# A change to a kernel

A Trainium2 kernel in Tile. Each change is traced through the code before it is run; then its result is given, and at the end why.

## The inputs

From the reference program:

~~~python
D_MODEL = 2048
BATCH = 1
SEQ = 256
DEPTH = 2
GRID_W = 64
CTX_LEN = 256
HD = 64
H_A = 8
D_A = H_A * HD
H_B = 12
HKV_B = 4
D_B = H_B * HD
KV_B = HKV_B * HD
H_C = 6
NOPE_C = 128
ROPE_DIM = 64
QK_C = NOPE_C + ROPE_DIM
V_C = 128
D_C = H_C * V_C
Q_LORA = 768
KV_LORA = 512
D_MIX = D_A + D_B + D_C
N_IN = 3 * D_A + D_B + 2 * KV_B + Q_LORA + KV_LORA + ROPE_DIM + D_MIX
NA_ROWS = 8
NA_COLS = 16
SW_WINDOW = 128
SW_BLOCK = 128
Q_BLOCK = 128
ROPE_BASE = 10000.0
ADA_SCALE = 0.5
EPS = 1e-6
NEG_INF = -1e30
DEPTH_2 = 1
MEM_LEN = 256
SG_CHUNK = 128
SG_GROUPS = 8
SG_WIDTH = D_MODEL // 2
SG_GROUP_DIM = SG_WIDTH // SG_GROUPS
GLA_HEADS = 4
GLA_DK = D_MODEL // 2
GLA_DV = D_MODEL
GLA_HEAD_K = GLA_DK // GLA_HEADS
GLA_HEAD_V = GLA_DV // GLA_HEADS
GLA_GATE_RANK = 16
GLA_TAU = 16.0
GLA_CHUNK = 64
GLA_LOG_DECAY_MIN = -1.0
XA_HEADS = 4
XA_HEAD_DIM = 128
XA_WIDTH = XA_HEADS * XA_HEAD_DIM
D_FF = 5632
CONV_WIDTH = 3
_drawn_inputs = setup_inputs
def setup_inputs(seed=0):
    out = dict(first_inputs(seed))
    for name, value in second_inputs(seed + 1).items():
        if name != "x":
            out[name + "_2"] = value
    return out
def setup_inputs(seed=0):
    import zlib
    import numpy as np
    out = dict(_drawn_inputs(seed))
    spreads = {}
    factors = {'norm_w': 8.0,
     'b_ada': 8.0,
     'qn_a': 8.0,
     'kn_a': 8.0,
     'rpb_a': 8.0,
     'qn_b': 8.0,
     'kn_b': 8.0,
     'sink_b': 8.0,
     'qa_norm': 8.0,
     'kva_norm': 8.0,
     'w_qb': 2.855,
     'qn_c': 8.0,
     'kn_c': 8.0,
     'sg_ln_b_2': 64.0,
     'ffn_conv_b_2': 31.608,
     'pre_norm_mix_2': 7.51,
     'sg_ln_g_2': 8.0,
     'sg_b_2': 8.0,
     'gla_w_gate2_2': 8.0,
     'gla_b_gate_2': 24.45,
     'gla_norm_g_2': 8.0,
     'post_norm_mix_2': 8.0,
     'pre_norm_xa_2': 8.0,
     'mem_norm_g_2': 8.0,
     'post_norm_xa_2': 8.0,
     'pre_norm_ffn_2': 8.0,
     'post_norm_ffn_2': 8.0}
    for name, (base, spread) in spreads.items():
        noise = np.random.default_rng([zlib.crc32(name.encode()), seed]).standard_normal(out[name].shape)
        drawn = base * np.exp(spread * noise) if base else spread * noise
        out[name] = __import__('jax').numpy.asarray(drawn.astype(out[name].dtype))
    for name, factor in factors.items():
        out[name] = (out[name] * factor).astype(out[name].dtype)
    return out
~~~

## The kernel

This version passes the check below. Parts that the changes do not touch are left out, as marked.

~~~python
import math
from contextlib import ExitStack
import numpy as np
import concourse.bass as bass
import concourse.tile as tile
from concourse import mybir
from concourse._compat import with_exitstack
from concourse.masks import make_identity
F32 = mybir.dt.float32
F32R = mybir.dt.float32r
AF = mybir.ActivationFunctionType
# ... lines 12 to 18 stand in the diff
EPS = 1e-6
NEG = -1e30
N_IN = 6208
# ... lines 22 to 26 left out
for _l in range(2):
# ... lines 28 to 30 left out
    _vt(f"gate{_l}", 16)
# ... lines 32 to 53 left out
def constants():
# ... lines 55 to 60 left out
    st = np.clip(qc - 8, 0, 48)
    put("amask", np.where((kc[None] >= st[:, None]) & (kc[None] < st[:, None] + 16), 0.0, NEG))
# ... lines 63 to 72 left out
    same = p[:, None] // 64 == p[None] // 64
# ... lines 74 to 77 left out
_N512 = lambda n, first=0: [[(first + 512 * j, 512)] for j in range(n)]
CHUNKS = {
# ... lines 80 to 96 left out
def packed(name, w):
    rows, chunks = CHUNKS[name]
    out = []
    for ch in chunks:
        x = np.concatenate([w[:, c:c + n] for c, n in ch], axis=1)
        out.append(x.reshape(rows // 256, 2, 128, -1).transpose(0, 2, 1, 3).ravel())
    return np.concatenate(out)
def packed_ada(w):
    x = w[0].reshape(16, 128, 3, D)
    out = [x[:, :, :2, 128 * k0:128 * (k0 + n)].ravel() for k0, n in PARTS]
    for l, a, b in ((0, 2, 3), (1, 0, 2), (1, 2, 3)):
        out.append(w[l][:, a * D:b * D].reshape(4, 512, -1, 128).transpose(0, 2, 3, 1).ravel())
    return np.concatenate(out)
class Weights:
    def __init__(self, ap, name):
        self.ap, self.at, o = ap, {}, 0
        rows, chunks = CHUNKS[name]
        for ch in chunks:
            self.at[tuple(ch)] = o
            o += rows * sum(n for _, n in ch)
    def block(self, k0, pieces):
        n = sum(m for _, m in pieces)
        return n, bass.AP(tensor=self.ap.tensor, offset=self.ap.offset + self.at[tuple(pieces)] + k0 * 128 * n,
                          ap=[[2 * n, 128], [n, 2], [1, n]])
class Act:
    def __init__(self, T, n, make):
        self.T, self.n, self.make, self.per, self.units = T, n, make, 512 // T, []
        self.limit, self.ahead = -(-n // self.per), 1
    def need(self, u):
        while len(self.units) < min(u + 1, self.limit):
            self.units.append(self.make(len(self.units)))
    def part(self, kt, which):
        u = kt // self.per
        self.need(u + self.ahead)
        o = kt % self.per * self.T
        return self.units[u][which][:, o:o + self.T]
    def tok(self, kt, col):
        return tuple(self.part(kt, w)[:, col * 128:col * 128 + 128] for w in (0, 1))
class Pair:
    def __init__(self, a, b):
# ... lines 137 to 154 stand in the diff
        self.sm = ctx.enter_context(tc.tile_pool(name="small", bufs=8))
        self.ps = ctx.enter_context(tc.tile_pool(name="psum", bufs=1, space=bass.MemoryType.PSUM))
# ... lines 157 to 175 left out
    def name(self, n):
        self.nu += 1
        return f"{n}_{self.nu}"
# ... lines 179 to 182 left out
    def B(self, name, tag=None, bufs=2, cols=512, dt=F32):
        return self.bp.tile([128, cols], dt, name=self.name(name), tag=tag or name, bufs=bufs)
    def psum(self, tag, name="p"):
        return self.ps.tile([128, 512], F32, name=self.name(f"{name}{tag}"), tag=tag,
                            bufs={"d": 4, "s": 2, "t": 1, "o": 1}[tag])
    def small(self, n=16):
        return self.sm.tile([128, 16], F32, name=self.name("sm"), tag="s", bufs=40)[:, :n]
# ... lines 190 to 226 stand in the diff
    def rstd(self, ss, n, count):
        nc = self.nc
# ... lines 229 to 232 left out
    def copy(self, out, in_, scale=None):
        nc = self.nc
        self.alt = (self.alt + 1) % 6
        if self.alt:
            if scale is None:
                nc.scalar.activation(out, in_, AF.Copy)
            elif isinstance(scale, float):
# ... lines 240 to 249 left out
    def halves(self, src, new=None):
        hi, lo = (new or self.U)("hi", dt=F32R), (new or self.U)("lo", dt=F32R)
# ... lines 252 to 256 left out
    def weights(self, w, k0, pieces):
        nc = self.nc
        raw = self.str.tile([128, 2, 512], F32, name=self.name("raw"), tag="raw", bufs=3)
# ... lines 260 to 262 left out
        for j in range(2):
            hi = self.str.tile([128, 512], F32R, name=self.name("hi"), tag="hi", bufs=4)
            lo = self.str.tile([128, 512], F32R, name=self.name("lo"), tag="lo", bufs=4)
            self.split(hi[:, :n], lo[:, :n], raw[:, j, :n])
            out.append((hi, lo))
        return out
    def dense(self, act, kts, w, pieces, cols, evac, what="d", skip={}):
# ... lines 270 to 272 left out
        for i in range(0, len(kts), 2):
            ks = kts[i:i + 2]
            wt = self.weights(w, ks[0], pieces)
            for (hi, lo), kt in zip(wt, ks):
                first, last = kt == kts[0], kt == kts[-1]
                for t in cols:
                    xh, xl = act.tok(kt, t)
                    a = slice(skip.get(t, 0), n)
# ... lines 281 to 287 stand in the diff
        nc = self.nc
        T, per, nk = act.T, act.per, act.n
        nt = sum(p[1] for p in pieces) // 128
        banks = [self.psum("d", what) for _ in range(-(-nt // per))]
        for k0 in range(0, nk, 2):
            for j, (hi, lo) in enumerate(self.weights(w, k0, pieces)):
                kt = k0 + j
                xh, xl = act.part(kt, 0), act.part(kt, 1)
                for c in range(nt):
                    s = slice(c * 128, c * 128 + 128)
                    p = banks[c // per][:, c % per * T:c % per * T + T]
                    nc.tensor.matmul(p, lhsT=hi[:, s], rhs=xh, start=kt == 0 and c % per == 0, stop=False,
# ... lines 300 to 306 stand in the diff
        ss, out = self.small(len(tiles)), self.small(1)
        for i, t in enumerate(tiles):
# ... lines 309 to 314 left out
    def unit(self, T, ks, src, gain=None, rb=None, shift=None, new=None):
        nc = self.nc
        n = len(ks) * T
        pt = self.psum("s", "tr")
        for j, kt in enumerate(ks):
            for t in range(T // 128):
                o = j * T + t * 128
                nc.tensor.transpose(pt[:, o:o + 128], src(kt, t), self.ident)
        if gain is None:
            return self.halves(pt[:, :n], new)
        h = self.temp("h")
        for j, kt in enumerate(ks):
            for s in range(T // 256):
                a = slice(j * T + s * 256, j * T + s * 256 + 256)
# ... lines 329 to 335 left out
        return self.halves(h[:, :n], new)
# ... lines 337 to 345 left out
    def normT(self, X, gain, shift=None, ss=None, now=False):
        T = 128 * len(X)
        per = 512 // T
        rb = []
        def row():
            r = [self.rstd(ss[t] if ss else self.sumsq(X[t]), 1, D) for t in range(len(X))]
            rb.append(self.rows(r, self.temp("rb", tag="rb", bufs=2)))
        def make(u):
            if not rb:
                row()
            return self.unit(T, [u * per + i for i in range(per)],
                             lambda kt, t: X[t][kt // 4][:, kt % 4 * 128:kt % 4 * 128 + 128], gain, rb[0], shift)
        if now:
            row()
        return Act(T, NKT, make)
    def scores(self, qk, nk, mask=None, sink=None):
# ... lines 362 to 374 left out
        P = self.temp("P", tag="P", bufs=3)
# ... lines 376 to 389 left out
    def PT(self, nk):
        return [self.temp("PT", tag="PT", bufs=5) for _ in range(nk // 256)]
# ... lines 392 to 401 left out
class Block1(K):
    def silu_c(self):
        nc = self.nc
        self.cv = self.B("cv", bufs=1, cols=32).rearrange("p (s k) -> p s k", s=2)
# ... lines 406 to 413 left out
    def ada_tile(self, l):
        if l not in self.adaT:
            self.adaT[l] = self.B(f"adaT{l}", bufs=1, cols=96).rearrange("p (b s k) -> p b s k", b=3, s=2)
# ... lines 417 to 425 left out
    def ada_pe(self, k0, n, cst, done):
# ... lines 427 to 429 left out
        st = {}
        def step(kt):
            if kt == 0:
                st[0] = self.psum("o", "ada")
            acc = st[0]
# ... lines 435 to 439 left out
            else:
                raws = [self.temp("raw", tag="PT", bufs=5) for _ in range(2)]
# ... lines 442 to 447 left out
        def end():
            sb = self.temp("ada")
            nc.scalar.activation(sb[:, :W], st[0][:, :W], AF.Copy)
# ... lines 451 to 459 left out
            done()
        return [lambda kt=kt: step(kt) for kt in range(NKT)] + [end]
    def ada_steps(self, l, b0, nb, streams):
        nc = self.nc
        w, ns, n = self.a["w_ada"], len(streams), 16 * nb
        st = {}
        at0 = w.offset + ((0 if l == 0 else 16) + (0 if l == 0 else 16 * b0)) * D * 128 + 2 * D * D
        def step(q, i):
            if q == i == 0:
                st["p"] = self.B("adaP", bufs=1, cols=256)[:, :ns * n * 4].rearrange("p (s k q) -> p s k q", s=ns, q=4)
            if i == 0:
                for s in streams:
                    st[s] = self.B("cb")
# ... lines 473 to 483 left out
        def end():
# ... lines 485 to 493 left out
    def gate(self, l, s, n):
        nc = self.nc
        t = self.adaT[l]
        pt = self.psum("t", "gate")
        for j in range(4):
            nc.tensor.matmul(pt[:, 128 * j:128 * j + 128],
                             lhsT=t[:, 2, s, 4 * n + j:4 * n + j + 1].to_broadcast([128, 128]),
                             rhs=self.ident, start=True, stop=True, skip_group_check=True)
        g = self.N("G")
        self.copy(g, pt)
        return g
    def rope_tables(self, l):
        nc = self.nc
        self.rt = {}
        vb = self.a["vb64"]
# ... lines 509 to 554 left out
        return self.B(name, tag="N", bufs=8)
    def stacked(self, src, cols, scales, outs, pars, low=None, back=False):
# ... lines 557 to 567 left out
        half = lambda x: slice(64 * x, 64 * x + 64)
# ... lines 569 to 587 left out
        nc.scalar.activation(hi, x, AF.Identity, scale=sc)
        nc.vector.scalar_tensor_tensor(lo, x, sc, hi.bitcast(F32), op0=OP.mult, op1=OP.subtract)
# ... lines 590 to 607 left out
    def layer(self, l, h, hl, hcols, qcols, x_get, x_put):
# ... lines 609 to 612 left out
        T = 128 * len(qcols)
        per = 512 // T
# ... lines 615 to 617 left out
        def Y(ct):
            if ct // per not in Yu:
                Yu[ct // per] = self.U("Y")
            return Yu[ct // per][:, ct % per * T:ct % per * T + T]
        def to_nat(key):
            def f(t, ps, o=0):
                x = N[key, t] = self.N(key)
                self.copy(x[:, o:o + ps.shape[-1]], ps)
            return f
        def to_va(t, ps):
            V["va", t] = self.U("va")
            self.copy(V["va", t], ps)
        def vb_part(t, ps):
            if ("vb", t // 2) not in V:
                V["vb", t // 2] = self.U("vb")
            self.copy(V["vb", t // 2][:, t % 2 * 256:t % 2 * 256 + 256], ps)
        def cq_part(o):
            def f(t, ps):
                x = self.B("cqx", bufs=4, cols=256) if o == 0 else self.N("cq")
                self.copy(x[:, :ps.shape[-1]], ps)
                N.setdefault(("cq", t), []).append(x[:, :ps.shape[-1]])
            return f
        def ckv_part(o):
            def f(t, ps):
                n = min(512 - o, ps.shape[-1])
                if ("ckv", t) not in N:
                    N["ckv", t] = [self.N("ckv")]
                self.copy(N["ckv", t][0][:, o:o + n], ps[:, :n])
                if n < ps.shape[-1]:
                    N["kpe", t] = self.B("kpe", bufs=4, cols=64)
                    self.copy(N["kpe", t], ps[:, n:])
            return f
        def multi(*fs):
            def f(t, ps):
                o = 0
                for n, g in fs:
                    g(t, ps[:, o:o + n])
                    o += n
# ... lines 656 to 665 left out
        def q_stack(g, key, m, i, cols, scales):
            def go():
                for hd in (2 * m, 2 * m + 1):
                    if T == 512 or hd % 2 == 0:
                        u = self.U("q", dt=F32R)
                    Q[g, hd] = u[:, 512 - T:] if hd % 2 else u[:, :T]
# ... lines 672 to 681 left out
        def norm_b(key, t, nq, nk):
            x = N[key, t]
            xv = normed(x, nq + nk)
            if t < 2:
                o = N[key, t] = self.N("ro")
                ov = o.rearrange("p (n d) -> p n d", n=8)
                if nq:
                    self.rope(ov[:, :nq], xv[:, :nq], "qb", t)
                if nk:
                    self.rope(ov[:, nq:nq + nk], xv[:, nq:], "kb", t)
        gq, gk = self.gains[l, "qb"], self.v(f"kn_b{l}")
        q_sc, k_sc = ([0.125, gq] if both else [0.125]), [None, gk]
        def stages(fs):
            for f in fs:
                self.push(f)
        def attend(job, makes, ms):
            for i, m in enumerate(ms):
                if i + 1 < len(ms):
                    stages(makes[i + 1])
                queue(job, [m])
        lora, kpr, kss = {}, {}, {}
        def lora_norm(seg, cols, gname):
            src = {}
            n = sum(x.shape[-1] for x in N[seg, cols[0]])
            def norm(t):
                xs = N.pop((seg, t))
# ... lines 708 to 717 left out
        def proc_kpe():
            def go(t):
                x = N.pop(("kpe", t))
                kss[t] = self.B("kss", bufs=4, cols=1)
                nc.scalar.activation(self.temp("sq")[:, :64], x, AF.Square, accum_out=kss[t])
                kpr[t] = self.B("kpr", bufs=4, cols=64)
# ... lines 724 to 730 left out
        def job_ab(g, m, s):
            k0, nk, kts = keys(s)
            PTs, P, Hs = {}, {}, {}
            def load(hd, q):
                H = Hs[hd, q] = self.B("H", bufs=4, cols=256)
                Hv = H.rearrange("p (a b) -> p a b", a=4)
                rp = a["rp"]
                for r in range(2):
                    base = ((l * 8 + hd) * 15 + 7 - (2 * q + r)) * 128
                    nc.sync.dma_start(Hv[64 * r:64 * r + 64], bass.AP(tensor=rp.tensor, offset=rp.offset + base,
                                                                      ap=[[1, 64], [128, 4], [1, 64]]))
                nc.gpsimd.tensor_tensor(Hv, Hv, self.c("amask")[:, None, :].to_broadcast([128, 4, 64]), op=OP.add)
            def first(hd, q):
                t = 2 * s + q
                kw = {}
                if (hd, q) in Hs:
                    kw["mask"] = (0, Hs[hd, q])
                if g == "b":
                    kw["sink"] = (self.sink[:, hd:hd + 1], self.nsink[:, hd:hd + 1])
                    if s == 0:
                        kw["mask"] = (128, self.c("bm0")) if t == 0 else (0, self.c("bm1"))
                kv = hd // 3 if g == "b" else hd
                r = slice(kv % 2 * 64, kv % 2 * 64 + 64)
                x, ks = Q[g, hd][:, t * 128:t * 128 + 128], slice(k0, k0 + nk)
                P[hd, q] = self.scores([(x, KK[g, kv][:, ks]), (x[r], KL[g, kv // 2][r, ks])], nk, **kw)
            def second(hd, q):
                if q == 0:
                    PTs[hd] = self.PT(nk)
                self.turn(P.pop((hd, q)), nk, PTs[hd], q)
            def val(hd, kt):
                if g == "a":
                    return V["va", kt][:, hd * 64:hd * 64 + 64]
                o = kt % 2 * 256 + hd // 3 * 64
                return V["vb", kt // 2][:, o:o + 64]
            def end():
# ... lines 766 to 770 left out
                else:
                    self.copy(y, po)
# ... lines 773 to 781 stand in the diff
            st, P = {}, {}
            def first(q):
                tt = slice((2 * s + q) * 128, (2 * s + q) * 128 + 128)
                ks = slice(k0, k0 + nk)
                r = slice(po, po + 64)
                x, y, z = ([p[:, tt] for p in Q["c", hd]], [p[:, ks] for p in KK["c", hd]], Q["cr", hd][:, tt])
                P[q] = self.scores([(x[0], y[0]), *([(x[0], y[1]), (x[1], y[0])] if len(x) == 2 else []),
                                    (z, KK["cr", hd][:, ks]), (z[r], KL["cr", j][r, ks])], nk)
            def second(q):
                if q == 0:
                    st[0] = self.PT(nk)
                self.turn(P.pop(q), nk, st[0], q)
            def end():
                vs = [V[kt // 2, j][:, kt % 2 * 256 + hd % 2 * 128:kt % 2 * 256 + hd % 2 * 128 + 128] for kt in kts]
                p = self.values([(0, st[0], vs)], nk)
                ct = 10 + hd
# ... lines 798 to 805 stand in the diff
                    u = ct0 // per + i
                    if u * per >= 10:
                        Zu[u] = self.U("Z")
                        nc.scalar.activation(Zu[u], p, AF.Silu)
                        continue
# ... lines 811 to 814 left out
            self.side_rate = self.rates["z"]
            self.denseT(hl, w_in, [(4160 + 128 * ct0, 512)], evac, what=f"L{l}z")
        def dn(pieces, cols, evac, what, skip={}):
            self.side_rate = self.rates[what]
            self.dense(h if cols == hcols else hl, KTS, w_in, pieces, cols, evac, what=f"L{l}{what}", skip=skip)
        def queue(job, ms):
            for m in ms:
                for s in streams:
                    job(m, s)
# ... lines 824 to 826 left out
        def group_a():
            makes = []
            for m in range(4):
                q = q_stack("a", f"a{m // 2}", m, m % 2 * 2, qcols, a_sc[0])
                makes.append([q, k_stack("a", f"a{m // 2}", m, 4 + m % 2 * 2, a_sc[1])])
# ... lines 832 to 837 left out
        if both:
            self.first_products(h, w_in, [([(1024, 512)], to_va, lambda t: V["va", t]),
# ... lines 840 to 843 left out
            dn([(2560, 512)], hcols, multi((256, vb_part), (256, cq_part(0))), "vb")
# ... lines 845 to 852 left out
            dn([(3072, 512)], hcols, cq_part(256), "cq")
            lora_norm("cq", qcols, "qa_norm")
            dn([(3584, 288)], hcols, ckv_part(0), "ckv")
            dn([(3872, 288)], hcols, ckv_part(288), "ckv")
            lora_norm("ckv", hcols, "kva_norm")
# ... lines 858 to 861 left out
        else:
            dn([(2816, 256)], qcols, cq_part(0), "cq")
            dn([(1024, 512)], hcols, to_va, "va")
# ... lines 865 to 867 left out
            dn([(2304, 512)], hcols, multi((256, to_nat("kb")), (256, vb_part)), "kb")
            self.urge([lambda t=t: norm_b("kb", t, 0, 4) for t in hcols])
            dn([(3584, 288)], hcols, ckv_part(0), "ckv")
            dn([(3872, 288)], hcols, ckv_part(288), "ckv")
            lora_norm("ckv", hcols, "kva_norm")
            proc_kpe()
            self.urge([k_stack("b", "kb", i, 2 * i, k_sc) for i in range(2)])
            for i in range(2):
                dn([(1536 + 384 * i, 384)], qcols, to_nat(f"qb{i}"), "qb")
                makes = [[q_stack("b", f"qb{i}", 3 * i + k, 2 * k, qcols, q_sc)] for k in range(3)]
                self.urge([lambda t=t, i=i: norm_b(f"qb{i}", t, 6, 0) for t in qcols], makes[0])
                attend(jb, makes, range(3 * i, 3 * i + 3))
            dn([(3072, 512)], qcols, cq_part(256), "cq")
            lora_norm("cq", qcols, "qa_norm")
# ... lines 882 to 889 left out
        def r_stack(kind, j, src, cols, scales):
            def go():
                if kind == "q":
                    u = [self.U("q", dt=F32R) for _ in range(T // 256)]
                    outs, low = [u[0][:, :T], u[-1][:, 512 - T:]], None
                    Q["cr", 2 * j], Q["cr", 2 * j + 1] = outs
                else:
                    outs, low = [self.U("k", dt=F32R) for _ in range(2)], self.U("kl", dt=F32R)
# ... lines 898 to 903 left out
        def c_q(j):
            self.dense(lora["cq"], list(range(6)), wq, [(384 * j, 384)], qcols, to_nat("qc"), what=f"L{l}qc")
            src = {}
            xs = {t: N.pop(("qc", t)) for t in qcols}
# ... lines 908 to 921 left out
        def c_k(j):
# ... lines 923 to 930 left out
            self.dense(lora["ckv"], list(range(4)), wk, [(512 * j, 512)], hcols, evac, what=f"L{l}kc")
            src = {}
            xs = {t: N.pop(("kc", t)) for t in hcols}
# ... lines 934 to 938 left out
                for i in range(2):
                    nc.vector.tensor_scalar(x[:, 256 + 64 * i:320 + 64 * i], kpr[t], r[:, i:i + 1], None, op0=OP.mult)
# ... lines 941 to 947 stand in the diff
            c_k(j)
# ... lines 949 to 955 stand in the diff
            return self.halves(Yu[u])
        act = Act(T, NKT, gated)
        act.ahead = 0
        w_out = self.w(f"w_out{l}")
        xo, G_, ss = {}, {}, {}
        self.side_rate = self.rates["out"]
# ... lines 962 to 967 stand in the diff
                xo[t, j] = x_put(t, j)
                (nc.vector if j == 3 else nc.gpsimd).tensor_tensor(xo[t, j], src, tmp, op=OP.add)
                if j == 0:
                    ss[t] = self.small(4)
                nc.scalar.activation(self.temp("sq"), xo[t, j], AF.Square, accum_out=ss[t][:, j:j + 1])
                if both and s == 0:
# ... lines 974 to 980 stand in the diff
        for t in qcols:
            tot[t] = self.small(1)
            nc.vector.tensor_reduce(tot[t], ss[t], op=OP.add, axis=AX.X)
        return [[xo[t, j] for j in range(4)] for t in qcols], [tot[t] for t in qcols]
    def first_products(self, h, w, chunks):
        h.limit = 0
        def steps(i):
            k0, n = PARTS[i]
            def done():
                h.limit = k0 + n
                h.need(k0 + 1)
            return self.ada_pe(k0, n, self.cst, done)
        for f in steps(0):
            f()
        self.side_rate = self.rates["first"]
        for i, (k0, n) in enumerate(PARTS):
# ... lines 997 to 1008 stand in the diff
            self.bp = es.enter_context(tc.tile_pool(name="blk1", bufs=1))
            self.dram = es.enter_context(tc.tile_pool(name="dram", bufs=1, space=bass.MemoryType.DRAM))
            X = []
            for nm in ("x", "ctx"):
                for t in range(2):
                    X.append([self.U("x0") for _ in range(4)])
# ... lines 1015 to 1017 left out
            gt = self.B("gt", bufs=1, cols=8)
            for l in range(2):
                for i, (n, k, sc) in enumerate((("qn_a", "qa", 0.125), ("qn_b", "qb", 0.125),
# ... lines 1021 to 1026 left out
            self.cst = self.B("cstat", tag="cb").rearrange("p (k m) -> p k m", m=32)
# ... lines 1028 to 1032 left out
            h = self.normT(X, *mod(0, 0), now=True)
            self.spill = self.dram.tile([256, D], F32, name="x1d")
            def xget(l):
                def f(t, j):
                    u = self.B("xo", tag="raw2", bufs=3)
                    src = (a["x" if t < 2 else "ctx"][0], self.spill)[l]
                    nc.gpsimd.dma_start(u, src[t % 2 * 128:t % 2 * 128 + 128, j * 512:j * 512 + 512])
                    return u
# ... lines 1041 to 1047 stand in the diff
            hl.need(0)
            hc = self.normT(X[2:], *mod(1, 1), ss=ss[2:])
# ... lines 1050 to 1057 stand in the diff
class Block2(Block1):
    def bcast(self, off, n, new):
        vb = self.a["vb"]
        out = []
        for j in range(0, n, 512):
            t = new("row")
            self.nc.gpsimd.dma_start(t, bass.AP(tensor=vb.tensor, offset=vb.offset + off + j, ap=[[0, 128], [1, 512]]))
            out.append(t)
# ... lines 1066 to 1068 left out
    def post(self, X, off, out=None):
# ... lines 1070 to 1072 left out
        ss = [self.small(4) for _ in range(2)]
        def evac(j):
            def f(t, ps):
                nc.scalar.activation(self.temp("sq"), ps, AF.Square, accum_out=ss[t][:, j:j + 1])
                y[t, j] = self.U("y")
                nc.vector.tensor_mul(y[t, j], ps, g[j])
            return f
        def close():
            s2 = [self.small(4) for _ in range(2)]
            tot = []
            rs = []
            for t in range(2):
                s1 = self.small(1)
                nc.vector.tensor_reduce(s1, ss[t], op=OP.add, axis=AX.X)
                rs.append(self.rstd(s1, 1, D))
            for j in range(4):
                for t in range(2):
                    nc.vector.scalar_tensor_tensor(X[t][j], y[t, j], rs[t], X[t][j], op0=OP.mult, op1=OP.add)
                    if out is None:
                        nc.scalar.activation(self.temp("sq"), X[t][j], AF.Square, accum_out=s2[t][:, j:j + 1])
                    else:
                        nc.sync.dma_start(out[0, t * 128:t * 128 + 128, j * 512:j * 512 + 512], X[t][j])
            if out is None:
                for t in range(2):
                    tot.append(self.small(1))
# ... lines 1098 to 1100 left out
    def mixer(self, X, ss):
# ... lines 1102 to 1108 left out
        self.bp = es.enter_context(self.tc.tile_pool(name="mixa", bufs=1))
        glr, la, vs = {}, {}, {}
        gT = self.B("gT", bufs=1, cols=256)
        nc.vector.memset(gT[:32], 1.0)
        g2 = self.B("g2", bufs=1, cols=1024)
        nc.gpsimd.dma_start(g2[0:16, :], a["gla_w_gate2_2"])
        nc.gpsimd.dma_start(g2[16:17, :], a["gb"])
        sgw = self.B("sgw", bufs=1, cols=1024).rearrange("p (g t) -> p g t", g=8)
# ... lines 1117 to 1119 left out
        sgb = self.B("sgb", bufs=1, cols=1024)
        nc.gpsimd.dma_start(sgb[0:1, :], a["sgb"])
        def vs_part(j, o):
            def f(t, ps):
                if (t, j) not in vs:
                    vs[t, j] = self.U("vs")
                nc.scalar.activation(vs[t, j][:, o:o + ps.shape[-1]], ps, AF.Gelu)
            return f
        def e_first(t, ps):
            glr[t] = self.B(f"glr{t}", bufs=1, cols=16)
# ... lines 1130 to 1136 left out
        def decay(t, j):
# ... lines 1138 to 1140 left out
            l, e = self.B("la", tag="m", bufs=4), self.U("e")
# ... lines 1142 to 1152 left out
        self.push(rank)
        for f in (decay, decay2):
            for t in T2:
                for j in range(2):
                    self.push(lambda f=f, t=t, j=j: f(t, j))
        self.dense(h, KTS, w, [(1784, 264)], T2, vs_part(1, 248), what="vs")
        ec, en, eb = {}, {}, {}
        dec = self.B("dec", bufs=1, cols=32).rearrange("p (d c) -> p d c", d=8)
        def exps(ch):
# ... lines 1162 to 1168 left out
                                 skip_group_check=True)
            pv = pt.rearrange("p (t k q) -> p k t q", t=2, k=2)
# ... lines 1171 to 1178 stand in the diff
        lg = self.bcast(3 * D, 1024, lambda n: self.B(n, tag="ln", bufs=4))
        lb = self.bcast(3 * D + 1024, 1024, lambda n: self.B(n, tag="ln", bufs=4))
# ... lines 1181 to 1193 left out
        def sg_mix(u):
# ... lines 1195 to 1203 left out
            sT[u] = self.B("sT", tag="m", bufs=4)
            self.copy(sT[u], pt)
        for t in T2:
            self.push(lambda t=t: sg_norm(t))
        for u in range(4):
            self.push(lambda u=u: sg_mix(u))
        V = {}
        def e_v(j):
            def f(t, ps):
                V[t, j] = self.U("v")
                self.copy(V[t, j], ps)
# ... lines 1215 to 1217 left out
        self.flush()
# ... lines 1219 to 1231 left out
        def gla(hd):
            qa, ka, kb = ec[hd], en[hd], eb[hd]
            at = self.B("gat")
            st = {}
            def inner():
                p = st[0] = self.psum("s", "gla")
# ... lines 1238 to 1242 left out
                for t in T2:
                    for d in range(2):
                        o = d * 256 + t * 128
                        nc.tensor.matmul(p[0:64, 256 + t * 64:320 + t * 64], lhsT=kb[:, o:o + 64],
# ... lines 1247 to 1251 left out
                for d in range(2):
                    o = d * 256
                    nc.scalar.activation(kb[:, o:o + 64], kb[:, o:o + 64], AF.Identity, scale=dec[:, 2 * hd + d, 1:2])
                    nc.scalar.activation(qa[:, o + 192:o + 256], qa[:, o + 192:o + 256], AF.Identity,
                                         scale=dec[:, 2 * hd + d, 2:3])
            def cross():
                p = self.psum("s", "glx")
                for d in range(2):
                    o = d * 256
                    nc.tensor.matmul(p[:, 0:128], lhsT=kb[:, o:o + 128], rhs=qa[:, o + 128:o + 256], start=d == 0,
                                     stop=d == 1)
                self.copy(at[:, 128:256], p[:, 0:128])
            def values(half):
                po = self.psum("o", "glv")
                for i in range(2):
                    c = slice((2 * half + i) * 128, (2 * half + i) * 128 + 128)
                    nc.tensor.matmul(po[:, i * 256:i * 256 + 256], lhsT=V[0, hd][:, c], rhs=at[:, 0:256], start=True,
                                     stop=False, skip_group_check=True)
                    nc.tensor.matmul(po[:, i * 256 + 128:i * 256 + 256], lhsT=V[1, hd][:, c], rhs=at[:, 256:384],
                                     start=False, stop=True, skip_group_check=True)
                O[hd, half] = self.U("o")
                nc.vector.tensor_copy(O[hd, half], po)
                st["sq", half] = self.B("osq")
                nc.scalar.activation(st["sq", half], O[hd, half], AF.Square)
            def norm():
                pn = self.psum("t", "gln")
                for t in T2:
                    for i in range(4):
                        o = i % 2 * 256 + t * 128
                        nc.tensor.matmul(pn[:, t:t + 1], lhsT=st["sq", i // 2][:, o:o + 128], rhs=self.ones[:, 0:1],
                                         start=i == 0, stop=i == 3, skip_group_check=True)
                r = self.rstd(pn[:, 0:2], 2, 512)
                st["r"] = r
            def scale():
                r = self.rows([st["r"][:, t:t + 1] for t in T2], self.B("or", bufs=1, cols=256))
# ... lines 1287 to 1289 left out
            self.push(inner, cross, lambda: values(0), lambda: values(1), norm, scale)
        for hd in range(4):
            gla(hd)
        ya, yb = [], []
        for c in range(2):
            def e_u(banks):
                for b, p in enumerate(banks):
# ... lines 1297 to 1299 left out
                    ya.append(self.halves(x))
            self.denseT(h, w, [(512 * c, 512)], e_u, what="u")
        self.flush()
        for c in range(4):
            def e_og(banks):
                for b, p in enumerate(banks):
# ... lines 1306 to 1308 left out
                    yb.append(self.halves(x))
# ... lines 1310 to 1315 left out
        for n in range(4):
            sg = {}
            def e_m(i):
                def f(banks):
                    for b, p in enumerate(banks):
                        sg[i, b] = self.B("sig", bufs=4)
                        nc.scalar.activation(sg[i, b], p, AF.Sigmoid)
                return f
            def e_p(i):
                def f(banks):
                    for b, p in enumerate(banks):
                        nc.vector.tensor_mul(sg[i, b], p, sg[i, b])
                        if i:
                            x = sg[0, b]
                            nc.vector.tensor_add(x, x, sg[1, b])
                            new = None if n == 0 else lambda name, dt: self.B(name, tag="mT", bufs=12, dt=dt)
                            mT.append(self.halves(x, new))
# ... lines 1333 to 1340 left out
        for u in range(8):
            self.push(lambda u=u: M.need(u))
        for j in range(4):
            self.dense(act, KTS, self.w("w_out_2"), [(512 * j, 512)], T2, ev(j), what="wo2")
        self.flush()
        es.close()
        return close(), M
    def memory(self):
        X = []
        for t in range(2):
            X.append([self.U("mem") for _ in range(4)])
# ... lines 1352 to 1354 left out
    def cross(self, X, ss, M):
# ... lines 1356 to 1359 left out
        def e_k(banks):
            for p in banks:
                Kt.append(self.U("xk"))
                self.copy(Kt[-1], p)
        def e_q(banks):
            for p in banks:
                Q.append(self.U("xq"))
# ... lines 1367 to 1374 left out
        def job(hd, q):
            P = {}
            b = hd % 2 * 256
            def first():
                P[0] = self.scores([(Q[hd // 2][:, b + q * 128:b + q * 128 + 128], Kt[hd // 2][:, b:b + 256])], 256)
            def second():
# ... lines 1381 to 1387 stand in the diff
        self.dense(M, KTS, self.w("xa_wv_2"), [(0, 512)], T2, e_v, what="xv")
        self.flush()
        units = []
        for u in range(2):
# ... lines 1392 to 1396 left out
            units.append(self.halves(x))
# ... lines 1398 to 1402 left out
    def ffn(self, X, ss, out):
# ... lines 1404 to 1406 left out
        for b in range(22):
            def evac(banks):
                c = {}
                for g, p in enumerate(banks):
                    c[g] = self.B("cv", bufs=4)
# ... lines 1412 to 1421 left out
                new = (lambda name, dt: self.B(name, tag="act", bufs=16, dt=dt)) if b < 8 else None
                units.append(self.halves(c[0], new))
            self.denseT(h, self.w("ffn_w_up_2"), [(256 * b, 256), (DFF + 256 * b, 256)], evac, what="up")
        ev, close = self.post(X, 2 * D, out)
        act = Act(256, 44, units.__getitem__)
        for j in range(4):
# ... lines 1428 to 1434 stand in the diff
            self.ffn(X, ss, out)
def host_arrays(inp):
    f = {k: np.asarray(v) for k, v in inp.items()}
    col = lambda v: v.reshape(-1, 128).T
    dup = lambda v: np.concatenate([v, v]).reshape(128, 1)
    vt = {}
    for l in range(2):
        b = f["b_ada"][l].reshape(3, D)
        vt[f"norm{l}"], vt[f"shift{l}"], vt[f"scale{l}"] = col(f["norm_w"][l]), col(b[0]), col(b[1])
        vt[f"gate{l}"] = col(b[2])
# ... lines 1445 to 1471 left out
    out["vb"] = np.concatenate([f["post_norm_mix_2"][0], f["post_norm_xa_2"][0], f["post_norm_ffn_2"][0],
# ... lines 1473 to 1496 left out
~~~

## The check

Each version is built for the chip and then run in the instruction-level simulator with its race detector on. The run must end, and the outputs must be finite and agree with the reference within bounds. A version can fail by a data race, a semaphore race, a deadlock, NaN or inf, wrong values, a read of memory that it has not written, or a refusal by the build. The simulator fills memory that was never written with NaN and refuses most reads of bytes that still belong to an earlier tile. Tile gives a tile its slot at its first write; tiles of one tag take their slots in the order in which the code first writes them, while other ready work may be reordered; a deadlock over slots is found when the kernel is built.

## Change 1, to the kernel above

~~~diff
--- before.py
+++ after.py
@@ -12,7 +12,6 @@
 OP = mybir.AluOpType
 AX = mybir.AxisListType
 UNITS = 50
-HOLD = 3
 FIRST = 24
 D = 2048
 NKT = D // 128
@@ -137,18 +136,17 @@
         self.a, self.b = a, b
     def tok(self, kt, col):
         return self.a.tok(kt, col) if col < 2 else self.b.tok(kt, col - 2)
-def wait():
-    pass
 class K:
-    rate = urate = 1.0
+    every, spaced, gap = 1.7, 1.3, 1.3
+    hold, after, lag, lag2, ahead = 6.0, 2.5, 3.5, 1.0, 2.5
     nparts = 1, 1
-    lag, lag2 = (wait,), ()
     def __init__(self, ctx, tc, a):
         self.tc, self.nc, self.a = tc, tc.nc, a
         nc = self.nc
-        self.jobs, self.running, self.credit = [], [], 0.0
-        self.urgent, self.asked, self.done, self.ucredit = [], 0, 0, 0.0
+        self.jobs, self.running, self.next = [], [], 0.0
+        self.urgent, self.asked, self.unext = [], 0, 0.0
         self.side, self.side_rate, self.side_credit = [], 0.0, 0.0
+        self.now = 0.0
         self.const = ctx.enter_context(tc.tile_pool(name="const", bufs=1))
         self.str = ctx.enter_context(tc.tile_pool(name="stream", bufs=3))
         self.up = ctx.enter_context(tc.tile_pool(name="units", bufs=1))
@@ -190,37 +188,56 @@
     def push(self, *stages):
         self.jobs.append((self.asked, list(stages)))
     def urge(self, first, then=()):
-        new = [*first, *([wait] * HOLD if then else []), *then]
-        self.urgent += new
-        self.asked += len(new)
-    def advance(self, start=True):
-        if start and self.jobs and self.jobs[0][0] <= self.done:
-            self.running.append(self.jobs.pop(0)[1])
+        self.asked += 1
+        self.urgent.append([self.now, [*first, *([self.hold, *then, self.after] if then else [])], self.asked])
+    def free(self):
+        return self.jobs and (not self.urgent or self.urgent[0][2] > self.jobs[0][0])
+    def serve(self):
+        for u in self.urgent:
+            while u[1] and self.now >= max(u[0], self.unext):
+                f = u[1].pop(0)
+                if isinstance(f, float):
+                    u[0] = self.now + f
+                    self.unext = min(self.unext, self.now)
+                else:
+                    self.unext = max(self.unext, self.now - self.spaced) + self.spaced
+                    f()
+            u[0] = max(u[0], self.now) if not u[1] else u[0]
+        self.urgent = [u for u in self.urgent if u[1] or u[0] > self.now]
         for j in self.running:
-            j.pop(0)()
-        self.running = [j for j in self.running if j]
-    def hurry(self):
-        self.urgent.pop(0)()
-        self.done += 1
-    def tick(self):
-        self.ucredit = min(self.ucredit + self.urate, len(self.urgent))
-        while self.ucredit >= 1:
-            self.ucredit -= 1
-            self.hurry()
-        self.credit = min(self.credit + self.rate, 2.0)
-        while self.credit >= 1:
-            self.credit -= 1
-            self.advance()
-        self.side_credit += self.side_rate
+            self.proceed(j)
+        while self.free() and self.now >= self.next:
+            job = self.jobs.pop(0)[1]
+            if isinstance(job[0], float):
+                self.next = self.now + job[0]
+                continue
+            self.next = max(self.next, self.now - self.every) + self.every
+            self.running.append([self.now, job])
+            self.proceed(self.running[-1])
+        self.running = [j for j in self.running if j[1]]
+    def proceed(self, j):
+        while j[1] and self.now >= j[0]:
+            f = j[1].pop(0)
+            if isinstance(f, float):
+                j[0] = self.now + f
+            else:
+                j[0] = self.now + (self.gap if j[1] and not isinstance(j[1][0], float) else 0.0)
+                f()
+    def tick(self, dt):
+        self.now += dt
+        self.serve()
+        self.side_credit += self.side_rate * dt
         while self.side_credit >= 1:
             self.side_credit -= 1
             if self.side:
                 self.side.pop(0)()
     def flush(self):
-        while self.urgent:
-            self.hurry()
-        while self.jobs or self.running:
-            self.advance()
+        while self.urgent or self.jobs or self.running:
+            t = [j[0] for j in self.running] + [max(u[0], self.unext) if u[1] else u[0] for u in self.urgent]
+            if self.free():
+                t.append(self.next)
+            self.now = max(self.now, min(t))
+            self.serve()
     def flush_side(self, left=0):
         while len(self.side) > left:
             self.side.pop(0)()
@@ -281,7 +298,7 @@
                     nc.tensor.matmul(ps[t][:, a], lhsT=xh, rhs=hi[:, a], start=first, stop=False)
                     nc.tensor.matmul(ps[t][:, a], lhsT=xh, rhs=lo[:, a], start=False, stop=False)
                     nc.tensor.matmul(ps[t][:, a], lhsT=xl, rhs=hi[:, a], start=False, stop=last)
-                self.tick()
+                    self.tick(3 * (a.stop - a.start) / 2400)
         for t in cols:
             evac(t, ps[t][:, skip.get(t, 0):n], *([skip[t]] if t in skip else []))
     def denseT(self, act, w, pieces, evac, what="e"):
@@ -300,7 +317,7 @@
                                      skip_group_check=True)
                     nc.tensor.matmul(p, lhsT=hi[:, s], rhs=xl, start=False, stop=False, skip_group_check=True)
                     nc.tensor.matmul(p, lhsT=lo[:, s], rhs=xh, start=False, stop=kt == nk - 1, skip_group_check=True)
-                self.tick()
+                self.tick(3 * nt * T / 2400)
         evac(banks)
     def sumsq(self, tiles):
         nc = self.nc
@@ -773,9 +790,9 @@
                 ready.add((m if g == "a" else 4 + m, s))
             for hd in (2 * m, 2 * m + 1):
                 for q in range(2):
-                    st = [lambda hd=hd, q=q: load(hd, q), wait] if g == "a" and s == 0 else []
-                    st += [lambda hd=hd, q=q: first(hd, q), *self.lag, lambda hd=hd, q=q: second(hd, q)]
-                    self.push(*st, *([*self.lag2, end] if hd % 2 and q else []))
+                    st = [lambda hd=hd, q=q: load(hd, q), self.ahead] if g == "a" and s == 0 else []
+                    st += [lambda hd=hd, q=q: first(hd, q), self.lag, lambda hd=hd, q=q: second(hd, q)]
+                    self.push(*st, *([self.lag2, end] if hd % 2 and q else []))
         def job_c(hd, s):
             k0, nk, kts = keys(s)
             j, po = hd // 2, hd % 2 * 64
@@ -798,8 +815,8 @@
                 o = ct % per * T + 256 * s
                 nc.vector.tensor_mul(Y(ct)[:, 256 * s:256 * s + 256], p, Zu[ct // per][:, o:o + 256])
                 ready.add((ct, s))
-            self.push(lambda: first(0), *self.lag, lambda: second(0))
-            self.push(lambda: first(1), *self.lag, lambda: second(1), *self.lag2, end)
+            self.push(lambda: first(0), self.lag, lambda: second(0))
+            self.push(lambda: first(1), self.lag, lambda: second(1), self.lag2, end)
         def z_chunk(ct0):
             def evac(banks):
                 for i, p in enumerate(banks):
@@ -941,7 +958,6 @@
             g = self.v(f"kn_cn{l}")
             self.urge([lambda t=t: norm(t) for t in hcols],
                       self.toT(pairs(src, 2), hcols, [g, g], c_put("k", j), np_) + [r_stack("k", j, src, hcols, [None])])
-        self.urate = 2.0
         for j in range(3):
             self.side_rate = self.rates["c"]
             c_q(j)
@@ -949,7 +965,6 @@
             queue(job_c, (2 * j, 2 * j + 1))
             if not both and j < 2:
                 z_chunk(4 * j)
-        self.urate = 1.0
         def gated(u):
             if u * per >= 10:
                 self.flush()
@@ -962,6 +977,8 @@
         for j in range(4):
             def evac(t, ps):
                 s = t // 2
+                if (s, j) not in G_:
+                    self.flush()
                 tmp = self.temp("ot")
                 nc.vector.tensor_tensor(tmp, ps, G_[s, j], op=OP.mult)
                 src = x_get(t, j)
@@ -974,7 +991,7 @@
                     nc.gpsimd.dma_start(self.spill[t * 128:t * 128 + 128, j * 512:j * 512 + 512], xo[t, j])
             self.flush_side(self.side_later)
             for s in streams:
-                G_[s, j] = self.gate(l, s, j)
+                self.push(lambda s=s, j=j: G_.update({(s, j): self.gate(l, s, j)}))
             for cols in ([0, 1], [2, 3]) if both and j == 3 else [qcols]:
                 self.dense(act, KTS, w_out, [(512 * j, 512)], cols, evac, what=f"L{l}out")
         tot = {}
@@ -997,12 +1014,12 @@
             if i + 1 < len(PARTS):
                 for f in steps(i + 1):
                     self.push(f)
-            self.rate = FIRST / (n * len(chunks))
+            self.every = n * len(chunks) * 2.56 / FIRST
             for pieces, put, dst in chunks:
                 evac = put if i == 0 else lambda t, ps: self.nc.vector.tensor_add(dst(t), dst(t), ps)
                 self.dense(h, list(range(k0, k0 + n)), w, pieces, [0, 1, 2, 3], evac, what="L0first")
             self.flush()
-        self.rate = 1.5
+        self.every = 1.7
     def block1(self):
         nc, a, tc = self.nc, self.a, self.tc
         with ExitStack() as es:
@@ -1041,7 +1058,7 @@
                 return f
             self.side = self.ada_steps(0, 2, 1, [0, 1]) + self.ada_steps(1, 0, 2, [0, 1])
             self.side_later = 64
-            self.rates = dict(first=0.0, vb=0.5, b=0.5, z=0.5, cq=0.5, ckv=0.5, c=0.0, out=0.5)
+            self.rates = dict(first=0, vb=0.2, b=0.2, z=0.2, cq=0.2, ckv=0.2, c=0, out=0.2)
             X, ss = self.layer(0, h, h, [0, 1, 2, 3], [0, 1, 2, 3], xget(0), lambda t, j: self.U("x1"))
             self.flush_side()
             hl = self.normT(X[:2], *mod(1, 0), ss=ss[:2])
@@ -1050,8 +1067,8 @@
             self.rope_tables(1)
             self.side = self.ada_steps(1, 2, 1, [0])
             self.side_later = 0
-            self.rates = dict(cq=0.15, va=0.15, a=0.15, kb=0.15, ckv=0.15, qb=0.15, z=0.15, c=0.15, out=0.15)
-            self.rate = 1.0
+            self.rates = dict(cq=0.06, va=0.06, a=0.06, kb=0.06, ckv=0.06, qb=0.06, z=0.06, c=0.06, out=0.06)
+            self.every = 1.7
             X, ss = self.layer(1, Pair(hl, hc), hl, [0, 1, 2, 3], [0, 1], xget(1),
                                lambda t, j: self.U("x2"))
         return X, ss
@@ -1171,8 +1188,7 @@
             for dst, k, sc in ((ec, 0, 1.0), (en, 0, -1.0), (eb, 1, 1.0)):
                 nc.scalar.activation(dst[u][:, o:o + 256].rearrange("p (t q) -> p t q", t=2), pv[:, k], AF.Exp, scale=sc)
             nc.vector.tensor_copy(dec[:, ch], ec[u][:, o:o + 256].rearrange("p (c q) -> p c q", c=4)[:, :, 63])
-        for _ in range(14):
-            self.push(wait)
+        self.push(18.0)
         for ch in range(8):
             self.push(lambda ch=ch: exps(ch))
         self.dense(h, KTS, w, [(1024, 512)], T2, vs_part(0, 0), what="vs")
@@ -1381,7 +1397,7 @@
                 if q == 0:
                     PT[hd] = self.PT(256)
                 self.turn(P[0], 256, PT[hd], q)
-            self.push(first, second)
+            self.push(first, self.lag, second)
         for hd in range(4):
             for q in T2:
                 job(hd, q)
@@ -1428,7 +1444,7 @@
             self.dense(act, list(range(44)), self.w("ffn_w_down_2"), [(512 * j, 512)], [0, 1], ev(j), what="down")
         close()
     def block2(self, X, ss, out):
-        self.rate = 1.0
+        self.every = 1.3
         ss, M = self.mixer(X, ss)
         ss = self.cross(X, ss, M)
         with self.tc.tile_pool(name="ffn", bufs=1) as self.bp:
~~~

### Trace

1. The hunks, in order.
- `HOLD` and `wait` go; class timings become floats (`every` 1.7, `gap` 1.3, `hold` 6.0, `after` 2.5, `lag` 3.5, `lag2` 1.0, `ahead` 2.5).
- `urge`, `free`, `serve`, `proceed`, `tick`, `flush`: a trace-time clock replaces credits; no tile is named, but the trace order of all pushed stages changes.
- `dense` ticks per `t` with `3*n/2400`; `denseT` ticks per `kt`.
- `job_ab`, `job_c`: float lags; tags "H" (4), "P" (3), "PT" (5), PSUM "s" (2), "o" (1).
- `urate` removed.
- out projection: `gate` is pushed; `evac` flushes if `G_[s, j]` is missing; PSUM "t" (1), tag "N" (8), PSUM "d" (4).
- `first_products`: `every` formula; `rates` rescaled.
- `mixer`: `self.push(18.0)`; `cross`: lag between `first` and `second`; `block2`: `every = 1.3`.

2. Clock scale. A 512-wide `dense` over 4 cols: 0.64 per tick, 2.56 per `kt`. Over 2 cols: 1.28 per `kt`, or less for 256 to 384 wide pieces. The old code ticked once per `kt`. Side rates: 0.2 × 2.56 = 0.51 against 0.5 per `kt`; layer 1 over 2 cols: 0.06 × 1.28 = 0.08 against 0.15. Leftover side steps are drained by `self.flush_side(self.side_later)` before the gates are pushed.

3. Type tests. All delays are float literals, so `isinstance(f, float)` holds. `self.push(18.0)` yields job `[18.0]`; `serve` pops it, sets `self.next = self.now + 18.0` and continues. `rates` entries of integer 0 are only multiplied. In `urge` with `then` empty the list is `first` alone. No job pushed in the printed lines ends in a float.

4. Does `flush` terminate? With only jobs left and `urgent` empty, `free()` is true and `self.next` enters `t`. With a job blocked, `urgent` is non-empty, so `t` is non-empty. An emptied entry has `u[0] = now + after` (`now` with `then` empty), and the filter `u[1] or u[0] > self.now` drops it once `now` reaches that. If entry A advances `unext`, B waits until `max(u[0], unext)`, which `min(t)` reaches. Each pass pops or drops something.

5. Jobs against urgent work. A job stores `asked` at push time; `free()` needs the oldest remaining entry to have an id above that. Every entry urged before the push has therefore run all its stages. This is the old `jobs[0][0] <= self.done` condition, made stricter by `after`.

6. Urgent entries against each other. The old queue was strictly FIFO. Now entry B can run during A's `hold` of 6.0. Layer 1: `urge([norm_b("kb", t)...])` has no `then`; it is the older entry, is served first in `for u in self.urgent`, and has no float, so its stages precede later entries. `k_stack("b","kb")` follows two `dense` calls later. In the C group, `c_q(j)` and `c_k(j)` entries use their own `src` dicts; `c_k`'s norm reads `kpr[t]`, from `proc_kpe`, long before. `lora["cq"]` depends on `lora_norm` lines 708 to 717, which are left out. Between `lora_norm` and `c_q` stand at least two further `dense` calls in layer 0; in layer 1 lines 882 to 889 decide and are left out.

7. Order among running jobs in `job_ab`, with `every` 1.7. Jobs J0..J3 = (hd0,q0), (hd0,q1), (hd1,q0), (hd1,q1) start near 0, 1.7, 3.4, 5.1. `first` sets `j[0] = now`, the float then gives `now + 3.5`. `second` at 3.5, 5.2, 6.9, 8.6; `end` at 9.6. Same stage lists and start order give `second(hd,0)` before `second(hd,1)`, since `running` is walked in order; `PTs[hd]` exists when q = 1 reads it. Two jobs can start in one tick (catch-up `max(next, now - every) + every`); list order still holds.

8. Mixed stage lists. For g = "a", s = 0 jobs carry `load, 2.5`, so `first` comes at +2.5 and `second` at +6; the following s = 1 jobs have `first` at +0. They use separate `PTs, P, Hs` dicts and other columns of `Y`, so data stays right. `stages(makes[i+1])` jobs sit ahead in `jobs` and are single-stage, run at start, so `Q[g, hd]` is set before the jobs that read it start.

9. Slot pressure on "P" (3). A P lives 3.5 from `first` to `second`; starts 1.7 apart give P at 0, 1.7, 3.4 live, the fourth at 5.1 after `second` at 3.5. `serve` proceeds running jobs before starting new ones. Mixed case: s = 0 jobs at 0, 1.7, 3.4, 5.1 write P at 2.5, 4.2, 5.9, 7.6, freed at 6.0, 7.7, 9.4, 11.1; s = 1 jobs at 6.8, 8.5 write P at 6.8, 8.5. At 7.6 live: 4.2, 5.9, 6.8, 7.6, four tiles on three slots. The fourth write waits for the P of 4.2, whose `turn` is traced at 7.7. Does that reader depend on the blocked write? `turn` reads its own P and writes PT through PSUM; the blocked `scores` holds a PSUM tile. With "s" at 2 slots: the blocked score holds one, and `turn` needs one if it uses "s". At 8.5 a second score could hold the other, but `turn`'s tile of 7.7 is first written earlier, so it gets the slot. The tags in `scores` and `turn` are in lines left out. Tile may reorder ready work, so no cycle is shown. The old code had the same mix: rate 1.5 with `load, wait`, but the shown argument is the slot order above.

10. "PT" (5). nk is 512 or 256, so 2 or 1 tiles per head. An A job set at s = 0 holds 4 until `end` near 5.1 + 6 + 1 = 12.1. The s = 1 set takes its first PT at 6.8 + 3.5 = 10.3 (fifth) and its second at 10.2 + 3.5 = 13.7, after that `end`. Five fit exactly. For B, consecutive s = 0 sets in layer 1: `end` at 9.6, next `second` at 6.8 + 3.5 = 10.3. Inside `cross`: PT per head, 4 heads of one tile, 4 of 5. With `every` 1.3 and lag 3.5 P starts 0, 1.3, 2.6, 3.9, first freed at 3.5: three live; tick rounding can make four, the case of step 9.

11. Pushed `gate`. It runs inside `dense` or in `evac`'s flush, before `tensor_tensor(tmp, ps, G_[s, j])`. `self.adaT[l]` gate columns are written by the side `end`, traced by `flush_side` before the push. The flush in `evac` happens while "d" tiles are held; pushed jobs use "t", "s", "o" and tag "N", not "d". `N("G")` tiles: 2 per j, freed by `evac`, against 8 slots. Lambda defaults bind `s`, `j`.

12. `first_products`. 17 steps at `every = n*chunks*2.56/24` take 17/24 of the part's clock; `self.flush()` finishes them before the next part reads `h`. `done` raises `h.limit` only after `end` writes the modulation.

13. `mixer`. `rank`, `decay`, `decay2` are single-stage jobs in FIFO order, and `exps` starts after them regardless of the 18.0. `gla` stages run 1.3 apart with jobs 1.3 apart: a staggered diagonal, older job first. "gat" (2): `at` lives from `inner` to `values(1)`, four jobs deep; the old per-tick `advance` produced the identical diagonal, and this trace reproduces it up to tick rounding, apart from a possible double start in the first tick.

14. Weighing. No new operand or shape appears; Tile derives dependencies from trace order, and steps 5 to 13 find producers traced before consumers. The remaining danger is a slot deadlock from the new interleaving ("P", "PT", "gat"), possible but not shown. The riskiest new access is the read of `G_[s, j]` in `evac`, closed by `if (s, j) not in G_: self.flush()`. The forecast is a pass, with a build-time deadlock the likeliest alternative.

Verdict before the run: it passes the check (chance of passing: 62 in 100).

### Result

The version deadlocked.

~~~text
DeadlockException: Deadlock detected!
Tile osq_5397_21735 (needed by I-21736, InstActivation from kernel.py::1291) is waiting for a slot of tag 'osq' of pool 'mixa' (bufs=2); all of that tag's slots are held by osq_5384_21675, osq_5387_21684.
Tile glnt_5415_21811 (needed by I-21812, InstMatmult from kernel.py::1297) is waiting for a slot of tag 't' of pool 'psum' (bufs=1); all of that tag's slots are held by glnt_5412_21798.
Tile og_5600_22889 (needed by I-22890, InstActivation from kernel.py::1323) is waiting for a slot of tag 't2' of pool 'stream' (bufs=3); all of that tag's slots are held by og_5549_22594, og_5552_22601, og_5597_22882.
Tile hi_5664_23256 (needed by I-23258, InstActivation from kernel.py::265) is waiting for a slot of tag 'hi' of pool 'stream' (bufs=4); all of that tag's slots are held by hi_5654_23188, hi_5656_23192, hi_5659_23222, hi_5661_23226.
Tile ogd_5652_23185 (needed by I-23202, InstMatmult from kernel.py::316) is waiting for a slot of tag 'd' of pool 'psum' (bufs=4); all of that tag's slots are held by ogd_5556_22609, ogd_5603_22896, ogd_5604_22897, ogd_5651_23184.
Tile raw_5678_23356 (needed by I-23357, InstDMACopy from kernel.py::278) is waiting for a slot of tag 'raw' of pool 'stream' (bufs=3); all of that tag's slots are held by raw_5663_23254, raw_5668_23288, raw_5673_23322.
If the tiles on a line above must be live at the same time, raise bufs= for their tag or give some of them another tag.
  line 1509, in kernel: with _tile.TileContext(nc) as tc:
~~~

## Trying a fix

osq_5397 waits on osq_5384 and osq_5387, the two `osq` slots. After idling, `serve` adds `every` to `now - every`, so `next` equals `now` and two `gla` jobs start together. Each `values` call creates three names, so 5384 and 5387 are both jobs' `values(0)` squares; 5397 is the first job's `values(1)` square. Its `norm` needs both its squares, and the second's needs a still later one: a cycle. glnt_5415 and the other lines follow. Removing the double start needs more: ticks of 1.28 stretch `gap` 1.3 to 2.56, while jobs three and four start 1.28 apart, interleaving likewise. A repair must write each head's squares adjacently; one stage for both halves does so for any pacing, without more memory. No other printed push splits such a pair.

~~~diff
--- before.py
+++ after.py
@@ -1304,5 +1304,5 @@
                     o = O[hd, i // 2][:, i % 2 * 256:i % 2 * 256 + 256]
                     nc.vector.scalar_tensor_tensor(o, o, self.v("gng", i), r, op0=OP.mult, op1=OP.mult)
-            self.push(inner, cross, lambda: values(0), lambda: values(1), norm, scale)
+            self.push(inner, cross, lambda: [values(half) for half in range(2)], norm, scale)
         for hd in range(4):
             gla(hd)
~~~

The `osq` order becomes both halves of one head, then both of the next, so `norm` always finds its pair in the two slots and frees them. No space is added. `gat` is released at the end of the merged stage, and PSUM "o" is used in turn as before. The remaining risk is a later deadlock that this one hid, in `cross` with "P" or "PT", or under left-out lines such as `rows`. A pass is likelier than not. Chance of passing: 80 in 100.

The patched version passed the check.

The run confirms that writing both squares of a head in one stage cures the cycle; the patched version was not run on a chip. The patch gives up the `gap` between the two `values` halves. "A repair must write each head's squares adjacently" holds only while "osq" keeps its two slots: as the message says, a larger `bufs=` or another tag is also a way to give tiles room, at the price of memory. The try looked at single pushes; `job_ab` also gathers "PT" tiles from several pushes before one `end`. The patch leaves those pushes as change 1 made them, and the check passed.

## Why change 1 failed

A tile gets its slot at its first write, and tiles of one tag are first written in code order, by the check's description of Tile. With the default `bufs=2`, "osq" holds just the pair that `norm` reads, so each head's pair has to be written consecutively. The old `advance` gave that order: one stage of each running job per tick, older job first, 0a, 0b, 1a, 1b.

On a chip. The build stops while the instructions are being ordered, so no program exists and nothing reaches a chip.

The trace in hindsight. Step 13 went wrong: "the old per-tick `advance` produced the identical diagonal, and this trace reproduces it up to tick rounding, apart from a possible double start in the first tick." It named both triggers and ran neither. It took stages to be 1.3 apart, though the `denseT` tick rounds them up, so the diagonal is not identical. The step counted only "gat" and never visited "osq", though `self.B("osq")`, the default `bufs=2` and `lhsT=st["sq", i // 2]` in `norm` are printed. Listing first writes tick by tick gives 0a, 1a, 0b on two slots.

Steps 7, 9 and 10 also timed stages on an unrounded clock, so their times are approximate. Step 3 said that no pushed job ends in a float, but the job `[18.0]` does; `serve` handles that job separately, so the slip is harmless. Step 2 called the leftover side steps drained, but with `self.side_later = 64` layer 0 may keep up to 64 of them until the later `self.flush_side()`; this plays no part in the deadlock. Step 14 suspected "P", "PT" and "gat", left out "osq", and called the read of `G_[s, j]` the riskiest access; the patched version keeps those sizes and that read, so none is a fault in that run.

To carry over. When a change alters how staged jobs interleave at trace time, run the scheduler with the real tick size and list the first-write order for every tag those stages allocate. Check first the tags where one reader needs as many tiles as the tag has slots.
